# A change to a kernel

A Trainium2 kernel in raw Bass. Each change is traced through the code before it is run; then its result is given, and at the end why.

## The inputs

From the reference program:

~~~python
D_MODEL = 1024
BATCH = 1
SEQ = 512
DEPTH = 1
DEC_BATCH = 8
DEC_SEQ = 4
PAST_LEN = 2048
PAGE_SIZE = 128
DN_HEADS = 8
DN_HEAD_DIM = 128
DN_WIDTH = DN_HEADS * DN_HEAD_DIM
CONV_W = 4
DN_CONV_CH = 3 * DN_WIDTH
DN_CHUNK = 64
NSA_HEADS = 16
NSA_KV_HEADS = 2
NSA_GROUP = NSA_HEADS // NSA_KV_HEADS
NSA_HEAD_DIM = 64
NSA_WIDTH = NSA_HEADS * NSA_HEAD_DIM
NSA_KV_WIDTH = NSA_KV_HEADS * NSA_HEAD_DIM
CMP_BLOCK = 32
CMP_STRIDE = 16
CMP_RATIO = CMP_BLOCK // CMP_STRIDE
SLC_BLOCK = 64
N_SELECT = 16
WINDOW = 512
Q_BLOCK = 64
N_EXPERTS = 64
TOP_K = 6
N_GROUPS = 8
TOPK_GROUPS = 4
D_EXPERT = 256
D_SHARED = 256
ROUTED_SCALE = 2.5
MOE_BLOCK = 128
D_IN_PROJ = 4 * DN_WIDTH + 2 * DN_HEADS + NSA_WIDTH + 6 * NSA_KV_WIDTH + 3 * NSA_HEADS + 2 * D_MODEL
DEEPNORM_ALPHA = (2.0 * DEPTH) ** 0.25
DEEPNORM_BETA = (8.0 * DEPTH) ** -0.25
LN_EPS = 1e-5
RMS_EPS = 1e-6
NEG = -1e30
FORCE_BONUS = 1e6
F32 = jnp.float32
kernel_name = 'hybrid_gdn_nsa_moe_deepnorm_step'
~~~

The reference program's inputs, by name, type and shape:

~~~text
x_prompt: float32 [1, 512, 1024]
x_sample: float32 [8, 4, 1024]
cache_cmp_kv: float32 [1, 160, 128, 2, 2, 64]
cache_slc_kv: float32 [1, 160, 128, 2, 2, 64]
cache_win_kv: float32 [1, 8, 512, 2, 2, 64]
state_delta_S: float32 [1, 8, 8, 128, 128]
state_delta_conv: float32 [1, 8, 3, 3072]
page_table: int32 [8, 16]
w_in: float32 [1, 1024, 8000]
dn_conv_w: float32 [1, 4, 3072]
dn_A_log: float32 [1, 8]
dn_dt_bias: float32 [1, 8]
dn_norm_w: float32 [1, 128]
nsa_cmp_w1: float32 [1, 2, 2048, 64]
nsa_cmp_pos: float32 [1, 2, 32, 64]
nsa_cmp_w2: float32 [1, 2, 64, 64]
w_out: float32 [1, 1024, 1024]
ln1_g: float32 [1, 1024]
ln1_b: float32 [1, 1024]
w_router: float32 [1, 1024, 64]
b_router: float32 [1, 64]
w_exp_gate: float32 [1, 64, 1024, 256]
w_exp_up: float32 [1, 64, 1024, 256]
w_exp_down: float32 [1, 64, 256, 1024]
w_sh_gate: float32 [1, 1024, 256]
w_sh_up: float32 [1, 1024, 256]
w_sh_down: float32 [1, 256, 1024]
ln2_g: float32 [1, 1024]
ln2_b: float32 [1, 1024]
~~~

## The kernel

This version passes the check below. Parts that the changes do not touch are left out, as marked.

~~~python
from contextlib import ExitStack
import numpy as np
import concourse.bass as bass
from concourse import mybir
D = 1024
NP_TOK = 512
NB, NT = 8, 4
NS_TOK = NB * NT
NTOK = NP_TOK + NS_TOK
PAST, PAGE, NPOOL = 2048, 128, 160
NPG = PAST // PAGE
H, DH = 8, 128
# ... lines 13 to 15 left out
NE, DE = 64, 256
ALPHA = 2.0 ** 0.25
NEG = -1e30
P = 128
KD = D // P
NTILE = 5
# ... lines 22 to 24 left out
LEVELS = 7
# ... lines 26 to 30 left out
TOP_K = 6
# ... lines 32 to 43 left out
ORDER = (0, 1, 4, 2, 3)
PLACE = [ORDER.index(t) for t in range(NTILE)]
SAMPLE = PLACE[4]
# ... lines 47 to 133 left out
def build(nc, io):
# ... lines 135 to 139 left out
    with ctx:
        def sb(name, shape, dt=fp32):
            return ctx.enter_context(nc.sbuf_tensor(name, shape, dt))
        def sem(name):
            taken.append(nc.alloc_semaphore(name=f"{name}_{stage[0]}"))
            return taken[-1]
# ... lines 146 to 163 left out
        hT = sb("hT", [P, KD, NTOK])
# ... lines 165 to 176 left out
        banks = [ctx.enter_context(nc.psum_tensor(f"bank{i}", [P, 512], fp32)) for i in range(8)]
# ... lines 178 to 230 left out
        S = [b(P), b(P)]
# ... lines 232 to 321 left out
        flat = [v.rearrange("p k n -> p (k n)") for v in (xT, qT)]
# ... lines 323 to 355 left out
        CHUNKS = [(pair, br, c) for pair in range(4) for br, n in ((1, 1), (0, 4)) for c in range(n)]
        NCHUNK = len(CHUNKS)
        JOBS = [(pair, br) for pair in range(4) for br in (1, 0)]
        LAST_OF = [max(x for x in range(NCHUNK) if CHUNKS[x][0:2] == job) for job in JOBS]
        PFILLS = [(jb, k) for jb, (pair, br) in enumerate(JOBS) for k in range(2 if br else 5)]
        FILL_STEP, at_step, room = [], 0, 0
        for jb, k in PFILLS:
# ... lines 363 to 366 left out
            FILL_STEP.append(at_step)
# ... lines 368 to 373 stand in the diff
            pair, br, c = CHUNKS[x]
# ... lines 375 to 384 left out
        x1 = d(NTILE, D)
        lnw = d(2, D)
        R = d(NTILE, 3, NE)
        pos = d(NTILE, NE)
        slots = d(P)
# ... lines 390 to 393 left out
        lnst = d(4)
# ... lines 395 to 400 stand in the diff
        early_gu = [d(2 * KD * DE), d(2 * KD * DE)]
        early_down = d(2 * D)
        x1T = d(KD, NTOK)
# ... lines 404 to 418 left out
        wout = [v[:, 0:KD // 2 * D].rearrange("p (k n) -> p k n", n=D) for v in flat]
        kv_flat = kvt.rearrange("p t c -> p (t c)")
        hT_flat = hT.rearrange("p k n -> p (k n)")
        rt = [kv_flat[:, 2 * D + n * NTILE * NE:2 * D + (n + 1) * NTILE * NE].rearrange("p (t e) -> p t e", e=NE) for n in range(6)]
        xg = [hT_flat[:, n * D:(n + 1) * D] for n in range(3)]
        onehot = [hT_flat[:, 3 * D + n * NTILE * P:3 * D + (n + 1) * NTILE * P].rearrange("p (t s) -> p t s", s=P) for n in range(2)]
# ... lines 425 to 427 left out
        hidT = kv_flat[:, 3 * D + 2 * DE:3 * D + 3 * DE].rearrange("p (f n) -> p f n", f=2)
        shgu_flat = shgu.rearrange("p k n -> p (k n)")
        ewgu = early_gu + [flat[1][:, 0:2 * KD * DE], flat[0][:, 0:2 * KD * DE], x1T.rearrange("p k n -> p (k n)")[:, 0:2 * KD * DE]]
        ewgu = [v.rearrange("p (m k n) -> p m k n", m=2, k=KD) for v in ewgu]
        ewd = [early_down, kv_flat[:, 0:2 * D], lnw.rearrange("p a d -> p (a d)"), shgu_flat[:, 0:2 * D], shgu_flat[:, 2 * D:]]
        ewd = [v.rearrange("p (f n) -> p f n", f=2) for v in ewd]
        ys = [arena[:, room_at + n * D:room_at + (n + 1) * D] for n in range(2)]
        sums = arena[:, room_at + 2 * D:room_at + 2 * D + 3 * 64].rearrange("p (j n) -> p j n", j=3)
# ... lines 436 to 443 stand in the diff
        we_in = [nc.alloc_semaphore(name=f"we_in{i}") for i in range(EBUF)]
        wd_in = [nc.alloc_semaphore(name=f"wd_in{i}") for i in range(EBUF)]
        over_i = sb("over_i", [1, 1], mybir.dt.int32)
        x1_rows = nc.dram_tensor("x1_rows", (NTOK, D), fp32).ap()
        y_rows = nc.dram_tensor("y_rows", (NTOK * TOP_K, D), fp32).ap()
# ... lines 449 to 464 left out
        def tok(t):
            return (t * P, P if t < 4 else NS_TOK)
# ... lines 467 to 549 left out
        y_banked = sem("y_banked")
# ... lines 551 to 563 left out
        o_banked = sem("o_banked")
# ... lines 565 to 585 left out
        def _(sp):
            for t in (0, 2):
                sp.dma_start(xrow[:, t], io["x_prompt"][0, t * P:t * P + P]).then_inc(x_in[t], 16)
# ... lines 589 to 618 left out
            sp.dma_start(hb[:, 0, :], io["dn_dt_bias"][0:1, :].to_broadcast([P, H])).then_inc(misc_in, 16)
            sp.dma_start(hb[:, 1, :], io["dn_A_log"][0:1, :].to_broadcast([P, H])).then_inc(misc_in, 16)
# ... lines 621 to 682 left out
        def _(pe):
# ... lines 684 to 727 left out
            def filler(h):
                done = [0]
                def fill(m):
                    for e in range(done[0], done[0] + m):
                        n, r = divmod(e, 8)
                        half, k0 = r // 4, r % 4 * 2
# ... lines 734 to 763 left out
            def delta(h):
# ... lines 765 to 788 left out
                for c in range(NCH):
                    cs = slice(c * P, (c + 1) * P)
# ... lines 791 to 796 left out
                for c in range(NCH):
                    cs = slice(c * P, (c + 1) * P)
# ... lines 799 to 809 left out
                for lv in range(1, LEVELS):
                    n = h * (LEVELS - 1) + lv
                    whole = lv < LEVELS - 1
# ... lines 813 to 915 left out
        def _(sc):
# ... lines 917 to 931 left out
            def save_kv(t):
                n = P if t < 4 else NS_TOK
                lo, hi = (banks[4 + (2 * t + half) % 4][64 * half * (t // 4):64 * half * (t // 4) + n] for half in range(2))
# ... lines 935 to 1093 left out
        def _(pool):
# ... lines 1095 to 1115 left out
            for h in range(H):
# ... lines 1117 to 1131 left out
                nc.gpsimd.tensor_tensor(vn8[0:32], vn[0:32, 4:5, :].to_broadcast([32, NB, P]),
                                        rows_s[:, :].rearrange("p (b o) -> p b o", o=1).to_broadcast([32, NB, P]), ALU.mult).then_inc(vn8_ready, 1)
                ends(h + 1)
        @block.vector
        def _(dve):
# ... lines 1137 to 1140 left out
            chunks = lambda ap: ap.rearrange("p (c i) -> p c i", c=4)
# ... lines 1142 to 1160 left out
            def conv_act(h, lo, hi, signal):
                if h == H:
                    return
                dve.wait_ge(ey_ready, 2 * h + (1 if hi < 3 else 2))
# ... lines 1165 to 1337 left out
        qd_banked = sem("qd_banked")
# ... lines 1339 to 1345 stand in the diff
        c_banked = sem("c_banked")
# ... lines 1347 to 1381 left out
        def _(sp):
            sp.dma_start(page_all[:, :], io["page_table"].rearrange("(o b) p -> o (b p)", o=1).to_broadcast([P, NB * NPG])).then_inc(ids_in, 16)
# ... lines 1384 to 1427 left out
            for pair in (2, 3):
                sp.wait_ge(pvx_banked, END_FILL[2 * (pair - 2)] + 1)
# ... lines 1430 to 1437 stand in the diff
            for n in range(ATT_BLOCKS):
# ... lines 1439 to 1641 left out
            def chunk_values(f):
# ... lines 1643 to 1651 left out
                else:
                    x = CHUNKS.index((pair, br, k))
                    for r in range(4):
                        for b2 in range(2):
# ... lines 1656 to 1661 stand in the diff
            last.then_inc(c_turned, 1)
# ... lines 1663 to 1674 left out
            for x in range(NSTEP_S):
                if x < NCHUNK:
                    chunk_scores(x)
                if x + 2 < NCHUNK:
                    turn_keys(x + 2)
# ... lines 1680 to 1693 stand in the diff
            step = Steps(sc, act_step)
# ... lines 1695 to 1808 left out
        def _(pool):
# ... lines 1810 to 1814 left out
            for n in range(4 * NB):
# ... lines 1816 to 1820 left out
                nc.gpsimd.indirect_dma_start(out=pages[n % QUADS], out_offset=None, in_=cmp_quads,
                                             in_offset=bass.IndirectOffsetOnAxis(ap=quad_i[:, n:n + 1], axis=0),
# ... lines 1823 to 1842 left out
            def gather(pair, c):
                n = slot_of(pair, c)
                for b2 in range(2):
                    k = (2 * pair + b2) * 4 + c
                    nc.gpsimd.indirect_dma_start(out=slots_kv[n][:, b2], out_offset=None, in_=slc_quads,
                                                 in_offset=bass.IndirectOffsetOnAxis(ap=quad_i[:, k:k + 1], axis=0),
# ... lines 1849 to 1891 left out
        def _(dve):
# ... lines 1893 to 2090 left out
            mine = lambda v: v[:, :, NP_TOK:].rearrange("p k (a n) -> p k a n", a=4)
            step(V.tensor_tensor(mine(mgB), banks[2][:, 0:256].rearrange("p (a k n) -> p k a n", a=4, k=KD), mine(mgB), ALU.mult))
            step(V.tensor_tensor(hT[:, :, NP_TOK:], hT[:, :, NP_TOK:], mgB[:, :, NP_TOK:], ALU.add))
# ... lines 2094 to 2099 stand in the diff
        o_banked = sem("o_banked")
        res_ready = sem("res_ready")
# ... lines 2102 to 2106 left out
        x1t_ready = sem("x1t_ready")
# ... lines 2108 to 2110 left out
        mask_ready = sem("mask_ready")
# ... lines 2112 to 2121 left out
        y_out = [sem("y_out0"), sem("y_out1")]
# ... lines 2123 to 2131 left out
        gu_banked = sem("gu_banked")
# ... lines 2133 to 2136 left out
        y_banked = sem("y_banked")
# ... lines 2138 to 2160 left out
        over_ys_ready = sem("over_ys_ready")
        rows_done = sem("rows_done")
        banks_done = sem("banks_done")
# ... lines 2164 to 2169 stand in the diff
        sum_saved = sem("sum_saved")
# ... lines 2171 to 2175 left out
        block = block_ctx.enter_context(nc.Block())
        NTURN = len(TURNS)
# ... lines 2178 to 2185 stand in the diff
        def columns(t):
            return [(i, FIRST[t] + i, slice(i * LIGHT, i * LIGHT + LIGHT) if len(TURNS[t]) == 2 else slice(0, P))
# ... lines 2188 to 2192 left out
        PASSES = (NTOK + P - 1) // P - 1
        def for_each_expert(eng, expert, before=None):
# ... lines 2195 to 2202 left out
        LAST = (4, 0, 1, 2, 3)
        PARTED = 3
        SHARED_FROM = 12
        def chunk_of(q, j):
            return 3 * (q - 1) + j + 2 if q else j
# ... lines 2208 to 2210 left out
        def sum_bank(q, half):
# ... lines 2212 to 2221 stand in the diff
            sp.dma_start(tokens, io["tokens"].rearrange("p (t c) -> p t c", c=2)).then_inc(r_in, 16)
            sp.dma_start(slots, io["slots"]).then_inc(r_in, 16)
# ... lines 2224 to 2226 left out
            sp.dma_start(rank64, io["rank64"]).then_inc(r_in, 16)
# ... lines 2228 to 2233 stand in the diff
            for t in ORDER:
                t0, n = tok(t)
                sp.wait_ge(x1_ready, PLACE[t] + 1)
                sp.dma_start(x1_rows[t0:t0 + n], x1[0:n, t]).then_inc(x1_out, 16)
            sp.wait_ge(order_saved, 1)
            for i in range(FIXED, NE - 2):
                which = bass.ds(sp.value_load(order[0:1, RANKS[i]:RANKS[i] + 1], min_val=0, max_val=NE - 1), 1)
                if i >= EBUF:
                    sp.wait_ge(gu_banked, TURN_OF[i - EBUF] + 1)
# ... lines 2243 to 2245 left out
                if i >= EBUF:
                    sp.wait_ge(y_banked, TURN_OF[i - EBUF] + 1)
                load_down(sp, i, which)
            both = [(i, bass.ds(sp.value_load(order[0:1, RANKS[i]:RANKS[i] + 1], min_val=0, max_val=NE - 1), 1)) for i in (NE - 2, NE - 1)]
            for i, which in both:
                sp.wait_ge(gu_banked, TURN_OF[i - EBUF] + 1)
                load_gate_up(sp, i, which)
            for i, which in both:
                sp.wait_ge(y_banked, TURN_OF[i - EBUF] + 1)
                load_down(sp, i, which)
            for m, name in enumerate(("ln2_g", "ln2_b")):
                sp.dma_start(late_ln[:, m], io[name].to_broadcast([P, D])).then_inc(ln2_in, 16)
# ... lines 2258 to 2269 stand in the diff
                r0 = NP_TOK * TOP_K + j * P
                sp.dma_start(chunks[j][0:n, 0], y_rows[r0:r0 + n]).then_inc(chunk_in[j], 16)
# ... lines 2272 to 2277 stand in the diff
                dst = io["out0"][0, t * P:(t + 1) * P] if t < 4 else io["out1"].rearrange("b t d -> (b t) d")
                sp.dma_start(dst, x1[0:tok(t)[1], t]).then_inc(out_done, 16)
            sp.wait_ge(out_done, 16 * NTILE)
        @block.gpsimd
        def _(pool):
            def gather(t):
# ... lines 2284 to 2287 left out
                nc.gpsimd.indirect_dma_start(out=xg[t % 3], out_offset=None, in_=x1_rows,
                                             in_offset=bass.IndirectOffsetOnAxis(ap=rows_i[:, t % 5, 0:1], axis=0),
                                             bounds_check=NTOK - 1, oob_is_err=False).then_inc(xg_in[t % 3], 16)
            def scatter(t):
                pool.wait_ge(ys_a, t + 1)
                pool.wait_ge(ys_v, t + 1)
                pool.sem_inc(pool_turns, 1)
# ... lines 2295 to 2313 stand in the diff
                nc.gpsimd.indirect_dma_start(out=xg[0], out_offset=None, in_=x1_rows,
                                             in_offset=bass.IndirectOffsetOnAxis(ap=rows_i[:, 0, 0:1], axis=0),
                                             bounds_check=NTOK - 1, oob_is_err=False).then_inc(over_xg_in, 16)
# ... lines 2317 to 2323 stand in the diff
            for_each_expert(pool, expert)
            pool.sem_inc(rows_done, 1)
        @block.tensor
        def _(pe):
# ... lines 2328 to 2345 stand in the diff
                t0, n = tok(t)
                pe.wait_ge(x1_ready, PLACE[t] + 1)
                for half in range(2):
                    i = 2 * PLACE[t] + half
                    if i >= 2:
                        pe.wait_ge(x1t_ready, i - 1)
                    for k in range(4):
                        last = tr(banks[4 + half][:, k * P:k * P + n], x1[0:n, t, (4 * half + k) * P:(4 * half + k + 1) * P], ident[0:n, 0:n])
                    last.then_inc(x1t_banked, 1)
            def logits(t):
                t0, n = tok(t)
                pe.wait_ge(x1t_ready, 2 * PLACE[t] + 2)
# ... lines 2358 to 2362 left out
            def shared_in(part, up, f, k0=0, k1=KD):
                cs = PARTS[part]
                n = cs.stop - cs.start
                bank = banks[(UP_BANK if up else GATE_BANK)[part][f]]
                for k in range(k0, k1):
                    last = mm(bank[:, 0:n], shgu[:, k, up * DE + f * P:up * DE + f * P + P], x1T[:, k, cs], start=(k == 0), stop=(k == KD - 1))
                if k1 == KD:
                    last.then_inc(s_up_banked if up else s_gate_banked, 1)
            def shared_down(t):
                tile, c = shared_of(t)
                t0, n = tok(tile)
# ... lines 2374 to 2385 stand in the diff
                    c = chunk_of(q, j)
                    pe.wait_ge(chunk_in[c], 16)
# ... lines 2388 to 2394 stand in the diff
                if t >= 1:
                    pe.wait_ge(list_ready, t)
                for n in range(NTILE):
                    for i, _, cols in columns(t):
                        last = mm(banks[7][cols, 0:3], onehot[t % 2][:, n, cols], rsel[t % 2][:, n, 3 * i:3 * i + 3],
# ... lines 2400 to 2406 left out
            def gate_up(t):
# ... lines 2408 to 2413 left out
                for k in range(KD):
# ... lines 2415 to 2434 stand in the diff
            logits(2)
            project(3, 1, 4, KD)
            pe.wait_ge(sh_in, 48)
            shared_in(0, 0, 0)
            shared_in(0, 0, 1)
            turn_rows(3)
            pe.wait_ge(res_ready, 10)
            shared_in(0, 1, 0, 0, 2)
            logits(3)
            def loads(u):
                mm(banks[5][0:NE, 0:1], mask[:, u], ones[:, 0:1], start=(u == 0), stop=(u == 4))
                return mm(banks[6][:, 0:NE], ones[:, :], mask[:, u], start=(u == 0), stop=(u == 4))
            def ahead_of(p):
                for u in range(p + 1):
# ... lines 2449 to 2460 stand in the diff
            pe.wait_ge(perm_ready, 2)
            mm(banks[6][0:1, 384:448], rank64[0:NE, 2 * NE + 1:2 * NE + 2], rk[2][0:NE], start=True, stop=True)
# ... lines 2463 to 2471 stand in the diff
            shared_in(1, 1, 0)
            make_list(1)
            shared_in(1, 1, 1)
# ... lines 2475 to 2478 left out
            for t in range(NTURN):
# ... lines 2480 to 2504 left out
                last.then_inc(y_banked, 1)
# ... lines 2506 to 2529 left out
            pe.wait_ge(ys_a, NTURN)
            pe.wait_ge(ys_v, NTURN)
# ... lines 2532 to 2541 stand in the diff
            actv = nc.scalar.activation
            score = rt[0]
            def save_turned(t):
                t0, n = tok(t)
                for half in range(2):
                    sc.wait_ge(x1t_banked, 2 * PLACE[t] + half + 1)
                    actv(x1T[:, 4 * half:4 * half + 4, t0:t0 + n], banks[4 + half][:, :].rearrange("p (k n) -> p k n", k=4)[:, :, 0:n],
                         ACT.Copy).then_inc(x1t_ready, 1)
            def exponents(a, b):
                sc.wait_ge(lg_banked, b)
                if a == 0:
                    sc.wait_ge(sc_zeroed, 1)
                for t in ORDER[a:b]:
                    actv(score[0:tok(t)[1], PLACE[t]], logits_of(t), ACT.Exp, scale=-1.0).then_inc(sc_exp, 1)
# ... lines 2556 to 2561 stand in the diff
                actv(xgT[:, 0:4], banks[0][:, :].rearrange("p (k n) -> p k n", k=4), ACT.Copy).then_inc(xt_saved_a, 1)
            def deviation(t):
                n = tok(t)[1]
                sc.wait_ge(var_ready, PLACE[t] + 1)
# ... lines 2566 to 2571 left out
            save_turned(4)
# ... lines 2573 to 2582 stand in the diff
            shared_gates(1, 1)
            save_rows(0)
            for t in range(NTURN):
                sc.wait_ge(gu_banked, t + 1)
# ... lines 2587 to 2592 left out
                if t >= 1:
                    sc.wait_ge(y_banked, t)
                actv(hidT, banks[3][:, 0:2 * P].rearrange("p (f n) -> p f n", f=2), ACT.Copy).then_inc(ht_saved, 1)
                sc.wait_ge(y_banked, t + 1)
                if t >= 2:
                    sc.wait_ge(y_out[t % 2], scattered(t - 2))
                actv(ys[t % 2][:, 0:512], banks[4][:, :], ACT.Copy).then_inc(ys_a, 1)
# ... lines 2600 to 2608 left out
            for q, t in enumerate(LAST):
                n = tok(t)[1]
# ... lines 2611 to 2613 left out
        def _(dve):
            step = Steps(dve, dve_step)
            V = nc.vector
# ... lines 2617 to 2632 stand in the diff
                nt = b - a
                dve.wait_ge(sc_exp, exps)
                sc_, se = score[:, a:b], sel_[:, a:b]
                step(V.tensor_scalar(sc_, sc_, 1.0, None, ALU.add))
                step(V.reciprocal(sc_, sc_))
                step(V.tensor_tensor(se, sc_, brow.rearrange("p (o e) -> p o e", o=1).to_broadcast([P, nt, NE]), ALU.add))
                eight = se.rearrange("p t (g j) -> p (t g) j", j=8)
                cut = lambda v, at, n: v.rearrange("p t e -> p (t e)")[:, at:at + nt * G * n].rearrange("p (t j) -> p t j", j=n)
                hi4, lo4 = cut(tmp, 0, 4), cut(tmp2, 0, 4)
                hi2, lo2 = cut(pre, 0, 2), cut(pre, 80, 2)
                mid2, mid1 = cut(pre, 160, 2), cut(pre, 240, 1)
                first, second = cut(tmp, 160, 1), cut(tmp2, 160, 1)
                step(V.tensor_tensor(hi4, eight[:, :, 0:4], eight[:, :, 4:8], ALU.max))
                step(V.tensor_tensor(lo4, eight[:, :, 0:4], eight[:, :, 4:8], ALU.min))
                step(V.tensor_tensor(hi2, hi4[:, :, 0:2], hi4[:, :, 2:4], ALU.max))
                step(V.tensor_tensor(mid2, hi4[:, :, 0:2], hi4[:, :, 2:4], ALU.min))
                step(V.tensor_tensor(lo2, lo4[:, :, 0:2], lo4[:, :, 2:4], ALU.max))
                step(V.tensor_tensor(lo2, lo2, mid2, ALU.max))
                step(V.tensor_tensor(first, hi2[:, :, 0:1], hi2[:, :, 1:2], ALU.max))
                step(V.tensor_tensor(mid1, hi2[:, :, 0:1], hi2[:, :, 1:2], ALU.min))
                step(V.tensor_tensor(second, lo2[:, :, 0:1], lo2[:, :, 1:2], ALU.max))
                step(V.tensor_tensor(second, second, mid1, ALU.max))
                g_ = gs[:, a:b].rearrange("p t (g o) -> p (t g) o", o=1)
                step(V.tensor_tensor(g_, first, second, ALU.add))
                wide = gs[:, a:b].rearrange("p t (o i) -> p t o i", o=1).to_broadcast([P, nt, G, G])
                tall = gs[:, a:b].rearrange("p t (j o) -> p t j o", o=1).to_broadcast([P, nt, G, G])
                above, equal = gr[0][:, a:b], gr[1][:, a:b]
                step(V.tensor_tensor(above, wide, tall, ALU.is_gt))
                step(V.tensor_tensor(equal, wide, tall, ALU.is_equal))
                step(V.tensor_tensor(equal, equal, before8.rearrange("p (o j) i -> p o j i", o=1).to_broadcast([P, nt, G, G]), ALU.mult))
                step(V.tensor_tensor(above, above, equal, ALU.add))
                step(V.tensor_reduce(gs[:, a:b], above, AX.X, ALU.add))
                step(V.tensor_scalar(gs[:, a:b], gs[:, a:b], 3.5, NEG, ALU.is_gt, ALU.mult))
                step(V.tensor_tensor(eight, eight, g_.to_broadcast([P, nt * G, 8]), ALU.add))
# ... lines 2667 to 2669 left out
            def best_experts(a, b):
                nt = b - a
                se, more, same, n_ = sel_[:, a:b], tmp[:, a:b], tmp2[:, a:b], cnt[:, a:b]
                for t in range(a, b):
                    step(V.max(v8[:, t], sel_[:, t]))
                sixth = v8[:, a:b, TOP_K - 1:TOP_K].to_broadcast([P, nt, NE])
                step(V.tensor_tensor(more, se, sixth, ALU.is_gt))
                step(V.tensor_reduce(n_, more, AX.X, ALU.add))
                step(V.tensor_scalar(n_, n_, -1.0, float(TOP_K), ALU.mult, ALU.add))
                step(V.tensor_tensor(same, se, sixth, ALU.is_equal))
                running(pre, tmp2, a, b)
                step(V.tensor_tensor(pre[:, a:b], pre[:, a:b], n_.rearrange("p (t o) -> p t o", o=1).to_broadcast([P, nt, NE]), ALU.is_le))
                step(V.tensor_tensor(same, same, pre[:, a:b], ALU.mult))
                whole = slice(a, SAMPLE) if a <= SAMPLE < b else slice(a, b)
                step(V.tensor_tensor(mask[:, whole], tmp[:, whole], tmp2[:, whole], ALU.add), mask_ready)
                rest = slice(0, NS_TOK)
                if a <= SAMPLE < b:
                    step(V.tensor_tensor(mask[rest, SAMPLE], tmp[rest, SAMPLE], tmp2[rest, SAMPLE], ALU.add), mask_ready)
            def shared_products(part):
                cs = PARTS[part]
                for f in range(2):
                    dve.wait_ge(s_up_banked, 2 * part + f + 1)
                    dve.wait_ge(s_sg_ready, 2 * part + f + 1)
# ... lines 2693 to 2706 left out
            def keep_list(t):
                dve.wait_ge(list_banked, t + 1)
                V.tensor_scalar(lempty[:, t % 5], banks[7][:, 0:2], 0.0, 1e5, ALU.is_equal, ALU.mult).then_inc(empty_ready, 1)
# ... lines 2710 to 2712 left out
            def save_rows(t):
                dve.wait_ge(xt_banked, t + 1)
# ... lines 2715 to 2721 stand in the diff
            dve.wait_ge(r_in, 144)
            step(V.tensor_copy(R[:, :, 0], tokens[:, :, 0:1].to_broadcast([P, NTILE, NE])))
# ... lines 2724 to 2734 stand in the diff
            step(V.tensor_tensor(mine[0:NE], banks[5][0:NE, 0:1], rank64[0:NE, 2 * NE:2 * NE + 1], ALU.add))
            step(V.tensor_copy(load, banks[6][:, 0:NE]))
            step(V.tensor_tensor(key, load, rank64[:, NE:2 * NE], ALU.add))
            step(V.scalar_tensor_tensor(same[0:NE], key[0:NE], mine[0:NE], rank64[0:NE, 0:NE], ALU.is_equal, ALU.mult))
            step(V.scalar_tensor_tensor(same[0:NE], key[0:NE], mine[0:NE], same[0:NE], ALU.is_gt, ALU.add))
            step(V.tensor_reduce(rcol[1][0:NE], same[0:NE], AX.X, ALU.add))
            step(V.tensor_scalar(perm[0:NE], slots[0:NE, 0:NE], 1.0, rcol[1][0:NE], ALU.subtract, ALU.is_equal), perm_ready)
# ... lines 2742 to 2768 left out
            for t in range(NTURN):
# ... lines 2770 to 2776 left out
                if t + 1 < NTURN:
                    save_rows(t + 1)
                if t + 3 < NTURN:
# ... lines 2780 to 2785 stand in the diff
                V.tensor_copy(ys[t % 2][:, 512:], banks[5][:, :]).then_inc(ys_v, 1)
                if shared_of(t):
                    tile, c = shared_of(t)
                    n = tok(tile)[1]
                    cs = slice(c * 256, c * 256 + 256)
                    dve.wait_ge(shared_banked, t - SHARED_FROM + 1)
# ... lines 2792 to 2798 stand in the diff
            def expert(e, n):
                V.tensor_tensor(onehot[0], slots.rearrange("p (o s) -> p o s", o=1).to_broadcast([P, NTILE, P]),
                                pos[:, :, bass.ds(e, 1)].to_broadcast([P, NTILE, P]), ALU.is_equal).then_inc(over_onehot_ready, 1)
                dve.wait_ge(over_list_banked, n)
                V.tensor_scalar(lempty[:, 0], banks[7][:, 0:2], 0.0, 1e5, ALU.is_equal, ALU.mult).then_inc(over_empty_ready, 1)
# ... lines 2804 to 2807 left out
# ... lines 2808 to 2815 stand in the diff
            dve.wait_ge(over_pos_moved, 1)
            V.tensor_scalar(pos, pos, float(P - LIGHT), None, ALU.add).then_inc(over_pos_shifted, 1)
# ... lines 2818 to 2820 left out
            for q, t in enumerate(LAST):
                n = tok(t)[1]
                dve.wait_ge(sum_banked, q + 1)
                dve.wait_ge(shared_saved, 4 * NTILE)
                for half in range(2):
                    cs = slice(half * 512, half * 512 + 512)
                    p0 = 0 if q else 64 * half
# ... lines 2828 to 2850 left out
    arrays, io = {}, {}
# ... lines 2852 to 2855 left out
        io[name] = nc.dram_tensor(f"in_{name}", v.shape, mybir.dt.from_np(v.dtype), kind="ExternalInput").ap()
# ... lines 2857 to 2861 left out
~~~

## The check

Each version is built for the chip and then run in the instruction-level simulator with its race detector on. The run must end, and the outputs must be finite and agree with the reference within bounds. A version can fail by a data race, a semaphore race, a deadlock, NaN or inf, wrong values, a read of memory that it has not written, or a refusal by the build. The simulator fills memory that was never written with NaN and refuses most reads of bytes that still belong to an earlier tile. The race detector takes semaphore waits and drains, with what follows from them, as order. Queue order serves between TensorE's matmuls and transposes, except in the row-tile case below; on another engine it does not order a compute instruction's write after an earlier compute instruction's read, whatever the distance. It also counts as data races, when nothing orders them, two engines on one PSUM bank and 32-partition quadrant, reads included; two matmuls from different row tiles of one tiling mode into one bank and quadrant; and two Pool instructions in which different Q7 cores both read or both write the same 16 partitions, the cores being counted from each operand's start partition. A wait on an engine's compute instruction covers its earlier compute instructions. Most reads of SBUF or PSUM bytes last written under another tensor's name are refused, padding included.

## Change 1, to the kernel above

~~~diff
--- before.py
+++ after.py
@@ -368,6 +368,7 @@
             room -= 1
         END_FILL = [max(f for f in range(len(PFILLS)) if PFILLS[f][0] == jb) for jb in range(8)]
         NSTEP_S = FILL_STEP[-1] + 1
+        FIRST_PIECES = {len(PFILLS) - 5 + n: (4 + n, 5 + n) for n in range(5)}
         def slot_of(pair, c):
             return (4 * pair + c) % 8
         def rows_of(x, b2, r):
@@ -395,6 +396,7 @@
         rsel = [d(NTILE, 6), d(NTILE, 6)]
         lgate = d(5, 1)
         lempty = d(5, 2)
+        last_id = d(1)
         hsT = d(2, NTOK)
         shd = d(2, D)
         keep_d = d.at
@@ -436,8 +438,12 @@
         assert room_at + 2 * D + 3 * 64 <= ARENA
         late_ln = ewd[EBUF - 1]
         x1T_flat = x1T.rearrange("p k n -> p (k n)")
-        chunks = [v[:, n * 2 * D:(n + 1) * 2 * D] for v in (flat[0], hT_flat, flat[1], x1T_flat, early_gu[0], early_gu[1]) for n in range(2)]
-        chunks += [early_down, kv_flat[:, 0:2 * D]]
+        pieces_of = lambda v: [v[:, n * 2 * D:(n + 1) * 2 * D] for n in range(2)]
+        chunks = pieces_of(early_gu[0]) + pieces_of(early_gu[1]) + pieces_of(x1T_flat) + [early_down, kv_flat[:, 0:2 * D], hT_flat[:, D:3 * D]]
+        READY_CHUNKS = len(chunks)
+        chunks += pieces_of(flat[1]) + pieces_of(flat[0]) + [lnw.rearrange("p a d -> p (a d)")]
+        places_last = onehot[1]
+        zero_row = hsT.rearrange("p f n -> p (f n)")[:, 0:D]
         chunks = [v.rearrange("p (g n) -> p g n", g=2) for v in chunks]
         rows_i = sb("rows_i", [P, 5, 2], mybir.dt.int32)
         order = sb("order", [1, NE], mybir.dt.int32)
@@ -1339,7 +1345,8 @@
         qd_ready = sem("qd_ready")
         slot_in = [sem(f"slot_in{n}") for n in range(8)]
         win_in = [sem(f"win_in{n}") for n in range(2)]
-        wout_in = sem("wout_in")
+        wout_in = [sem("wout_in0"), sem("wout_in1")]
+        first_banked = sem("first_banked")
         gate_out = sem("gate_out")
         kn_saved = sem("kn_saved")
         new_banked = sem("new_banked")
@@ -1430,8 +1437,9 @@
                 recent_rows(pair)
             for n, c in ((1, 1), (0, 3)):
                 sp.wait_ge(pvx_banked, fill_of(2, c) + 1)
-                sp.dma_start(wout[n], io["w_out"][0].rearrange("(n k p) e -> n p k e", n=2, p=P)[n]).then_inc(wout_in, 16)
-            sp.wait_ge(wout_in, 32)
+                sp.dma_start(wout[n], io["w_out"][0].rearrange("(n k p) e -> n p k e", n=2, p=P)[n]).then_inc(wout_in[n], 16)
+            for n in range(2):
+                sp.wait_ge(wout_in[n], 16)
         @block.tensor
         def _(pe):
             mm, tr = nc.tensor.matmul, nc.tensor.transpose
@@ -1656,6 +1664,15 @@
                             last = mm(banks[6][halves[b2], 0:P], PTr[f % 3][:, r, halves[b2]], rows_of(x, b2, r)[:, P:256],
                                       start=(k == 0 and r == 0), stop=False)
                 last.then_inc(pvx_banked, 1)
+            def first_tile(lo, hi):
+                for piece in range(lo, hi):
+                    r, half = piece // 8, piece // 4 % 2
+                    k = (4 if piece < 8 else 0) + piece % 4
+                    if piece in (0, 8):
+                        pe.wait_ge(wout_in[1 - r], 16)
+                    last = mm(banks[half][:, :], hT[:, k, 0:P], wout[k // 4][:, k % 4, half * 512:half * 512 + 512], start=(k == 4), stop=(k == 3))
+                    if piece == 15:
+                        last.then_inc(first_banked, 1)
             pe.wait_ge(c_ready, 1)
             for pair in range(4):
                 last = tr(banks[5][0:NCMP_S, pair * P:pair * P + P], Sc[:, pair], ident[:, :])
@@ -1680,14 +1697,22 @@
                 for f in range(len(PFILLS)):
                     if FILL_STEP[f] == x:
                         turn_probs(f)
+                        if f in FIRST_PIECES:
+                            first_tile(*FIRST_PIECES[f])
                         if f >= 1:
                             chunk_values(f - 1)
+                if x == NCHUNK:
+                    first_tile(0, 4)
+            first_tile(9, 10)
             chunk_values(len(PFILLS) - 1)
+            first_tile(10, 12)
             pe.wait_ge(on_saved, 9)
             for pair in range(4):
                 for par in range(2):
                     last = mm(banks[2][halves[par], pair * 64:pair * 64 + 64], orow[:, pair], o_perm[:, par], start=True, stop=True)
             last.then_inc(of_banked, 1)
+            first_tile(12, 16)
+            pe.wait_ge(first_banked, 1)
         @block.scalar
         def _(sc):
             actv = nc.scalar.activation
@@ -2094,6 +2119,8 @@
         block_ctx.close()
         end_block()
         dve_step = sem("dve_step")
+        x0_in = sem("x0_in")
+        ln_in = sem("ln_in")
         d_in = sem("d_in")
         r_in = sem("r_in")
         sh_in = sem("sh_in")
@@ -2164,6 +2191,10 @@
         ln2_in = sem("ln2_in")
         chunk_in = [sem(f"chunk_in{i}") for i in range(14)]
         sums_in = sem("sums_in")
+        zero_ready = sem("zero_ready")
+        zero_out = sem("zero_out")
+        id_ready = sem("id_ready")
+        last_ready = sem("last_ready")
         shared_banked = sem("shared_banked")
         shared_saved = sem("shared_saved")
         sum_banked = sem("sum_banked")
@@ -2178,8 +2209,8 @@
         SPLIT = 2 * P
         PARTS = (slice(0, SPLIT), slice(SPLIT, NTOK))
         GATE_BANK, UP_BANK = ((2, 3), (4, 5)), ((0, 1), (2, 3))
-        BATCHES = ((0, 3), (3, 4), (4, 5))
-        RES_BANKS = [2 * (PLACE[t] % 2) for t in range(NTILE)]
+        BATCHES = ((0, 3), (3, NTILE))
+        RES_BANKS = (0, 2, 0, 2)
         def logits_of(t):
             n, p = tok(t)[1], PLACE[t]
             return (banks[6] if p < BATCHES[0][1] else banks[7])[0:n, p * NE:(p + 1) * NE]
@@ -2212,10 +2243,11 @@
             return banks[(2 * q + half) % 8]
         @block.sync
         def _(sp):
-            sp.dma_start(x1[:, 0:4, :], io["x_prompt"][0].rearrange("(t p) d -> p t d", p=P)).then_inc(d_in, 16)
+            sp.dma_start(x1[:, 0], io["x_prompt"][0, 0:P]).then_inc(x0_in, 16)
+            for n, name in enumerate(("ln1_g", "ln1_b")):
+                sp.dma_start(lnw[:, n], io[name].to_broadcast([P, D])).then_inc(ln_in, 16)
+            sp.dma_start(x1[:, 1:4, :], io["x_prompt"][0, P:].rearrange("(t p) d -> p t d", p=P)).then_inc(d_in, 16)
             sp.dma_start(x1[0:NS_TOK, 4, :], io["x_sample"].rearrange("b t d -> (b t) d")).then_inc(d_in, 16)
-            for n, name in enumerate(("ln1_g", "ln1_b")):
-                sp.dma_start(lnw[:, n], io[name].to_broadcast([P, D])).then_inc(d_in, 16)
             sp.dma_start(wr, io["w_router"][0].rearrange("(k p) n -> p k n", p=P)).then_inc(r_in, 16)
             sp.dma_start(brow, io["b_router"].to_broadcast([P, NE])).then_inc(r_in, 16)
             sp.dma_start(before8, io["before8"].rearrange("p (a b) -> p a b", a=G)).then_inc(r_in, 16)
@@ -2228,6 +2260,11 @@
             sp.dma_start(shgu[:, :, 0:DE], io["w_sh_gate"][0].rearrange("(k p) n -> p k n", p=P)).then_inc(sh_in, 16)
             sp.dma_start(shgu[:, :, DE:], io["w_sh_up"][0].rearrange("(k p) n -> p k n", p=P)).then_inc(sh_in, 16)
             sp.dma_start(shd, io["w_sh_down"][0].rearrange("(k p) n -> p k n", p=P)).then_inc(sh_in, 16)
+            sp.wait_ge(zero_ready, 1)
+            whole = NTOK * TOP_K // P
+            sp.dma_start(y_rows[0:whole * P].rearrange("(n p) d -> p n d", p=P),
+                         zero_row.rearrange("p (o d) -> p o d", o=1).to_broadcast([P, whole, D])).then_inc(zero_out, 16)
+            sp.dma_start(y_rows[whole * P:], zero_row[0:NTOK * TOP_K - whole * P]).then_inc(zero_out, 16)
             for i in range(FIXED):
                 load_gate_up(sp, i, bass.ds(RANKS[i], 1))
                 load_down(sp, i, bass.ds(RANKS[i], 1))
@@ -2258,12 +2295,12 @@
             sp.dma_start(sums, io["sums"].rearrange("p (j n) -> p j n", j=3)).then_inc(sums_in, 16)
             def expert(e, n):
                 one = bass.ds(e, 1)
+                sp.wait_ge(y_banked, NTURN)
                 sp.dma_start(ewgu[0][:, 0], io["w_exp_gate"][0, one].rearrange("o (p k) n -> p (o k) n", p=P)).then_inc(over_w_in, 16)
                 sp.dma_start(ewgu[0][:, 1], io["w_exp_up"][0, one].rearrange("o (p k) n -> p (o k) n", p=P)).then_inc(over_w_in, 16)
                 sp.dma_start(ewd[0], io["w_exp_down"][0, one].rearrange("o (p f) n -> p (o f) n", p=P)).then_inc(over_w_in, 16)
                 sp.wait_ge(over_y_banked, n)
                 sp.sem_inc(over_sp_turns, 1)
-            sp.wait_ge(y_banked, NTURN)
             for_each_expert(sp, expert)
             sp.wait_ge(rows_done, 1)
             for j, n in ((0, P), (1, NS_TOK * TOP_K - P)):
@@ -2272,6 +2309,10 @@
             for q in range(1, NTILE):
                 mine = y_rows[LAST[q] * P * TOP_K:(LAST[q] + 1) * P * TOP_K].rearrange("(g j p) d -> p j g d", g=2, j=PARTED)
                 for j in range(PARTED):
+                    if chunk_of(q, j) == READY_CHUNKS:
+                        sp.wait_ge(gu_banked, NTURN)
+                    if chunk_of(q, j) == READY_CHUNKS + 4:
+                        sp.wait_ge(y_banked, NTURN)
                     sp.dma_start(chunks[chunk_of(q, j)], mine[:, j]).then_inc(chunk_in[chunk_of(q, j)], 16)
             for q, t in enumerate(LAST):
                 sp.wait_ge(out_ready, q + 1)
@@ -2295,19 +2336,21 @@
                 nc.gpsimd.indirect_dma_start(out=y_rows, out_offset=bass.IndirectOffsetOnAxis(ap=rows_i[:, t % 5, 1:2], axis=0),
                                              in_=ys[t % 2], in_offset=None,
                                              bounds_check=NTOK * TOP_K - 1, oob_is_err=False).then_inc(y_out[t % 2], 16)
-            pool.wait_ge(o_banked, NTILE)
+            nc.gpsimd.memset(zero_row, 0.0).then_inc(zero_ready, 1)
+            pool.wait_ge(o_banked, NTILE - 1)
             for u in range(3):
                 nc.gpsimd.memset(xg[u], 0.0).then_inc(xg_zeroed, 1)
             pool.wait_ge(xg_zeroed, 3)
             pool.wait_ge(x1_out, 16 * NTILE)
             for t in range(3):
                 gather(t)
-            for t in range(NTURN):
+            pool.wait_ge(zero_out, 32)
+            for t in range(NTURN - 1):
                 if t + 3 < NTURN:
                     gather(t + 3)
                 scatter(t)
             for u in range(2):
-                pool.wait_ge(y_out[u], 16 * ((NTURN + 1 - u) // 2))
+                pool.wait_ge(y_out[u], 16 * ((NTURN - u) // 2))
             def expert(e, n):
                 pool.wait_ge(over_list_ready, n)
                 pool.sem_inc(over_pool_turns, 1)
@@ -2317,7 +2360,7 @@
                 pool.wait_ge(over_ys_ready, n)
                 pool.sem_inc(over_pool_turns, 1)
                 nc.gpsimd.indirect_dma_start(out=y_rows, out_offset=bass.IndirectOffsetOnAxis(ap=rows_i[:, 0, 1:2], axis=0),
-                                             in_=ys[0], in_offset=None,
+                                             in_=ys[1], in_offset=None,
                                              bounds_check=NTOK * TOP_K - 1, oob_is_err=False).then_inc(over_y_out, 16)
                 pool.wait_ge(over_y_out, n * 16)
                 pool.sem_inc(over_pool_turns, 1)
@@ -2328,18 +2371,17 @@
             mm, tr = nc.tensor.matmul, nc.tensor.transpose
             def project(t, half, k0=0, k1=KD):
                 t0, n = tok(t)
-                if PLACE[t] >= 2 and half == 0 and k0 == 0:
-                    pe.wait_ge(res_ready, 2 * (PLACE[t] - 1))
+                if t >= 2 and half == 0 and k0 == 0:
+                    pe.wait_ge(res_ready, 2 * PLACE[t - 2] + 2)
                 for k in range(k0, k1):
                     last = mm(banks[RES_BANKS[t] + half][0:n, :], hT[:, k, t0:t0 + n], wout[k // 4][:, k % 4, half * 512:half * 512 + 512],
                               start=(k == 0), stop=(k == KD - 1))
                 if half and k1 == KD:
                     last.then_inc(o_banked, 1)
             def project_sample():
-                pe.wait_ge(res_ready, 2 * (SAMPLE - 1))
                 for k in range(KD):
-                    for half in range(2):
-                        last = mm(banks[RES_BANKS[4] + half][64 * half:64 * half + NS_TOK, :], hT[:, k, NP_TOK:], wout[k // 4][:, k % 4, half * 512:half * 512 + 512],
+                    for part in range(4):
+                        last = mm(banks[7][32 * part:32 * part + NS_TOK, 0:256], hT[:, k, NP_TOK:], wout[k // 4][:, k % 4, part * 256:part * 256 + 256],
                                   start=(k == 0), stop=(k == KD - 1))
                 last.then_inc(o_banked, 1)
             def turn_rows(t):
@@ -2374,12 +2416,17 @@
                 for f in range(2):
                     last = mm(banks[3][0:n, 256:512], hsT[:, f, t0:t0 + n], shd[:, f, c * 256:c * 256 + 256], start=(f == 0), stop=(f == 1))
                 last.then_inc(shared_banked, 1)
+            def add_last(q):
+                t0, n = tok(LAST[q])
+                for half in range(2):
+                    p0 = 0 if q else 64 * half
+                    mm(sum_bank(q, half)[p0:p0 + n, :], places_last[:, LAST[q], 0:n], ys[(NTURN - 1) % 2][:, half * 512:half * 512 + 512], start=True, stop=False)
             def add_sample():
                 for j, n in ((0, P), (1, NS_TOK * TOP_K - P)):
                     pe.wait_ge(chunk_in[j], 16)
                     for half in range(2):
                         last = mm(sum_bank(0, half)[64 * half:64 * half + NS_TOK, :], sums[0:n, j, 0:NS_TOK], chunks[j][0:n, 0, half * 512:half * 512 + 512],
-                                  start=(j == 0), stop=(j == 1))
+                                  start=False, stop=(j == 1))
                 last.then_inc(sum_banked, 1)
             def add_rows(q):
                 for j in range(PARTED):
@@ -2388,7 +2435,7 @@
                     for half in range(2):
                         for g in range(2):
                             last = mm(sum_bank(q, half)[64 * g:64 * g + 64, :], sums[:, j], chunks[c][:, g, half * 512:half * 512 + 512],
-                                      start=(j == 0), stop=(j == PARTED - 1))
+                                      start=False, stop=(j == PARTED - 1))
                 last.then_inc(sum_banked, 1)
             def make_list(t):
                 pe.wait_ge(onehot_ready, t + 1)
@@ -2415,20 +2462,20 @@
                     for _, i, cols in columns(t):
                         last = mm(banks[2 + 4 * (t % 2)][cols, :], xgT[:, k, cols], ewgu[i % EBUF][:, :, k], start=(k == 0), stop=(k == KD - 1))
                 last.then_inc(gu_banked, 1)
-            project(0, 0)
-            project(0, 1)
             project(1, 0)
             project(1, 1)
+            project_sample()
             turn_rows(0)
-            project_sample()
+            project(2, 0, 0, 4)
             logits(0)
+            project(2, 0, 4, KD)
             turn_rows(1)
-            project(2, 0, 0, 4)
+            turn_rows(4)
+            project(2, 1, 0, 4)
             logits(1)
-            turn_rows(4)
-            project(2, 0, 4, KD)
+            pe.wait_ge(res_ready, 6)
             logits(4)
-            project(2, 1)
+            project(2, 1, 4, KD)
             project(3, 0)
             turn_rows(2)
             project(3, 1, 0, 4)
@@ -2449,12 +2496,15 @@
                     last = mm(banks[7][:, p * NE:(p + 1) * NE], (tri if u == p else ones)[:, :], mask[:, u], start=(u == 0), stop=(u == p))
                 return last
             mask = rt[5]
-            pe.wait_ge(mask_ready, 3)
-            for u in range(4):
+            pe.wait_ge(mask_ready, 2)
+            for u in range(3):
                 loads(u)
             shared_in(0, 1, 0, 2, KD)
-            shared_in(0, 1, 1, 0, 5)
-            pe.wait_ge(mask_ready, 4)
+            shared_in(0, 1, 1)
+            pe.wait_ge(x1t_ready, 2 * NTILE)
+            shared_in(1, 0, 0, 0, 5)
+            pe.wait_ge(mask_ready, 3)
+            loads(3)
             loads(4).then_inc(cnt_banked, 1)
             for p in range(3):
                 ahead_of(p)
@@ -2463,9 +2513,7 @@
             mm(banks[6][:, 448:512], ones[0:NE, :], rk[3][0:NE], start=True, stop=True).then_inc(order_banked, 1)
             ahead_of(3)
             ahead_of(4).then_inc(pos_banked, 1)
-            shared_in(0, 1, 1, 5, KD)
-            pe.wait_ge(x1t_ready, 2 * NTILE)
-            shared_in(1, 0, 0)
+            shared_in(1, 0, 0, 5, KD)
             shared_in(1, 0, 1)
             make_list(0)
             pe.wait_ge(s_sg_ready, 2)
@@ -2532,10 +2580,14 @@
             for_each_expert(pe, expert)
             pe.wait_ge(banks_done, 1)
             pe.wait_ge(sums_in, 16)
+            pe.wait_ge(last_ready, NTILE)
+            for q in range(4):
+                add_last(q)
             add_sample()
             for q in range(1, NTILE):
-                if q == 4:
+                if q == 3:
                     pe.wait_ge(sum_saved, 2)
+                    add_last(4)
                 add_rows(q)
         @block.scalar
         def _(sc):
@@ -2556,6 +2608,8 @@
             def shared_gates(part, f):
                 cs = PARTS[part]
                 sc.wait_ge(s_gate_banked, 2 * part + f + 1)
+                if part == 0 and f == 0:
+                    sc.wait_ge(zero_out, 32)
                 actv(hsT[:, f, cs], banks[GATE_BANK[part][f]][:, 0:cs.stop - cs.start], ACT.Silu).then_inc(s_sg_ready, 1)
             def save_rows(t):
                 sc.wait_ge(xt_banked, t + 1)
@@ -2573,10 +2627,9 @@
             exponents(0, 3)
             deviation(2)
             save_turned(2)
-            exponents(3, 4)
             deviation(3)
             save_turned(3)
-            exponents(4, 5)
+            exponents(3, 5)
             shared_gates(0, 0)
             shared_gates(0, 1)
             shared_gates(1, 0)
@@ -2617,16 +2670,27 @@
             score, sel_, tmp, tmp2, pre, mask = rt
             def norm(t):
                 n = tok(t)[1]
-                dve.wait_ge(o_banked, PLACE[t] + 1)
-                for half in range(2):
-                    cs = slice(half * 512, half * 512 + 512)
-                    p0 = 64 * half if t == 4 else 0
-                    step(V.scalar_tensor_tensor(x1[0:n, t, cs], x1[0:n, t, cs], ALPHA, banks[RES_BANKS[t] + half][p0:p0 + n, :], ALU.mult, ALU.add), res_ready)
+                if t:
+                    dve.wait_ge(d_in, 32)
+                    dve.wait_ge(o_banked, PLACE[t])
+                else:
+                    dve.wait_ge(x0_in, 16)
+                if t < 4:
+                    for half in range(2):
+                        cs = slice(half * 512, half * 512 + 512)
+                        step(V.scalar_tensor_tensor(x1[0:n, t, cs], x1[0:n, t, cs], ALPHA, banks[RES_BANKS[t] + half][0:n, :], ALU.mult, ALU.add), res_ready)
+                else:
+                    for part in range(4):
+                        cs = slice(part * 256, part * 256 + 256)
+                        step(V.scalar_tensor_tensor(x1[0:n, t, cs], x1[0:n, t, cs], ALPHA, banks[7][32 * part:32 * part + n, 0:256], ALU.mult, ALU.add),
+                             res_ready if part % 2 else None)
                 for half in range(2):
                     step(V.bn_stats(bnst[0:n, half], x1[0:n, t, half * 512:half * 512 + 512]))
                 step(V.bn_aggr(lnst[0:n, 0:2], bnst[0:n]), var_ready)
                 dve.wait_ge(std_ready, PLACE[t] + 1)
                 step(V.reciprocal(lnst[0:n, 2:3], lnst[0:n, 3:4]))
+                if t == 0:
+                    dve.wait_ge(ln_in, 32)
                 step(V.scalar_tensor_tensor(x1[0:n, t], x1[0:n, t], lnst[0:n, 0:1], lnw[0:n, 0], ALU.subtract, ALU.mult))
                 step(V.scalar_tensor_tensor(x1[0:n, t], x1[0:n, t], lnst[0:n, 2:3], lnw[0:n, 1], ALU.mult, ALU.add), x1_ready)
             def best_groups(a, b, exps):
@@ -2715,7 +2779,6 @@
                 V.tensor_copy(xgT[:, 4:8], banks[1][:, :].rearrange("p (k n) -> p k n", k=4)).then_inc(xt_saved_v, 1)
             step(V.memset(mask[:, SAMPLE], 0.0))
             step(V.memset(score[:, SAMPLE], 0.0), sc_zeroed)
-            dve.wait_ge(d_in, 16 * 4)
             norm(0)
             norm(1)
             norm(4)
@@ -2724,11 +2787,9 @@
             best_groups(0, 3, 3)
             norm(2)
             best_experts(0, 3)
-            best_groups(3, 4, 4)
             norm(3)
-            best_experts(3, 4)
-            best_groups(4, 5, 5)
-            best_experts(4, 5)
+            best_groups(3, NTILE, 5)
+            best_experts(3, NTILE)
             dve.wait_ge(cnt_banked, 1)
             key, same, perm, caps, load = rk
             mine = rcol[0]
@@ -2780,6 +2841,11 @@
                     if t >= 2:
                         dve.wait_ge(y_out[t % 2], scattered(t - 2))
                     keep_list(t + 3)
+                if t + 3 == NTURN - 1:
+                    V.tensor_copy(last_id, banks[7][:, 0:1]).then_inc(id_ready, 1)
+                    dve.wait_ge(id_ready, 1)
+                    for n in range(NTILE):
+                        V.tensor_scalar(places_last[:, n], slots, float(n * P), last_id, ALU.add, ALU.is_equal).then_inc(last_ready, 1)
                 dve.wait_ge(y_banked, t + 1)
                 if t >= 2:
                     dve.wait_ge(y_out[t % 2], scattered(t - 2))
@@ -2792,7 +2858,7 @@
                     V.scalar_tensor_tensor(x1[0:n, tile, cs], x1[0:n, tile, cs], ALPHA, banks[3][0:n, 256:512], ALU.mult, ALU.add).then_inc(shared_saved, 1)
             def next_slots(r):
                 for u in range(2):
-                    dve.wait_ge(y_out[u], 16 * ((NTURN + 1 - u) // 2))
+                    dve.wait_ge(y_out[u], 16 * ((NTURN - u) // 2))
                 V.tensor_scalar(pos, pos, float(-P), None, ALU.add).then_inc(over_pos_moved, 1)
                 dve.wait_ge(over_pos_moved, r + 2)
                 dve.sem_inc(over_dve_turns, 1)
@@ -2808,8 +2874,8 @@
                 dve.wait_ge(over_list_ready, n)
                 V.scalar_tensor_tensor(hid, sg, lgate[:, 0], banks[2][:, DE:], ALU.mult, ALU.mult).then_inc(over_h_ready, 1)
                 dve.wait_ge(over_y_banked, n)
-                V.tensor_copy(ys[0][:, 0:512], banks[4][:, :])
-                V.tensor_copy(ys[0][:, 512:], banks[5][:, :]).then_inc(over_ys_ready, 1)
+                V.tensor_copy(ys[1][:, 0:512], banks[4][:, :])
+                V.tensor_copy(ys[1][:, 512:], banks[5][:, :]).then_inc(over_ys_ready, 1)
                 dve.wait_ge(over_y_out, n * 16)
                 dve.sem_inc(over_dve_turns, 1)
             V.tensor_tensor(pos, pos, capb.rearrange("p (o e) -> p o e", o=1).to_broadcast([P, NTILE, NE]), ALU.subtract).then_inc(over_pos_moved, 1)
~~~

### Trace

1. Hunks in order.
   - FIRST_PIECES: fills map to pieces of the tile-0 output projection.
   - `last_id = d(1)`: a new column. The `chunks` list is rebuilt; `places_last = onehot[1]`, and `zero_row` lies in `hsT`.
   - `wout_in` is split in two; `first_banked` is new; SP waits on both halves.
   - `first_tile` puts tile 0 in banks 0 and 1 in the previous block, spread over the fill loop.
   - New semaphores: x0_in, ln_in, zero_ready, zero_out, id_ready, last_ready.
   - BATCHES becomes ((0,3),(3,5)). RES_BANKS becomes (0, 2, 0, 2).
   - SP loads x1[:,0] and lnw first, zero-fills y_rows, and reads chunks back with finer waits.
   - Pool zeroes `zero_row`, expects NTILE-1 on o_banked, and scatters NTURN-1 turns. Overflow uses ys[1].
   - PE: new `project` wait, sample in bank 7, `add_last`, start=False sums, and a reordered schedule.
   - ACT: a zero_out wait, and exponents(3,5) last.
   - DVE: `norm`, the batch order, and last_id/places_last.

2. `chunks` count: 2+2+2 pieces, early_down, kv_flat and hT_flat[:, D:3*D] make READY_CHUNKS = 9. Two, two and lnw make 14. chunk_of(4,2) = 9+2+2 = 13, the last index. hT_flat has 8*544 = 4352 columns, and 3*1024+2*640 = 4352, so onehot[1] is clear of chunk 8.

3. Are the ready chunks read into buffers still in use? `rows_done` follows Pool's y_out waits for all turns but the last, so only the last turn can be unfinished. Experts 62 and 63 take slots 2 and 3 (flat[1], flat[0], ewd[2] = lnw), and these chunks wait on gu_banked or y_banked NTURN. For chunk 8, DVE runs `save_rows(t + 1)` before `ys_v` of turn t, so the last turn's transposes precede the scatter of turn NTURN-2. This holds if TURNS does not place 61 or lower in the last turn; that line is left out.

4. y_out counts: (NTURN-u)//2. With NTURN = 37, u=0 covers even turns 0..34, which is 18, and u=1 covers 1..35, which is 18. Both match the scatters made. `scattered(t - 2)` reaches NTURN-3 at most. Closed.

5. Zero rows: 544*6 = 3264, whole = 25, and 64 rows remain. Pool's memset precedes the DMA by zero_ready. ACT waits `zero_out, 32` before its first write of hsT, and Pool waits 32 before its first scatter. Closed.

6. o_banked: project(1), the sample, project(2) and project(3) give 1, 2, 3, 4. PLACE = [0,1,3,4,2], and `dve.wait_ge(o_banked, PLACE[t])` asks 1, 2, 3, 4 for tiles 1, 4, 2, 3. Closed. res_ready reaches 2, 4, 6, 8, 10 in the order 0, 1, 4, 2, 3; the sample gives two, on parts 1 and 3.

7. Bank 7: the sample result is in columns 0:256, in four quadrants. logits(2), p=3, goes to bank 7 columns 192:256. PE passes `pe.wait_ge(res_ready, 6)` before logits(4), hence before logits(2). Closed.

8. Reuse of the residual banks by `project`. RES_BANKS[2] = 0: project(2) waits res_ready 2*PLACE[0]+2 = 2, so tile 0 has been read. RES_BANKS[3] = 2: project(3) waits 2*PLACE[1]+2 = 4, so tile 1 has been read. Closed for the projections.

9. Who writes banks 2 and 3 after project(3)? The printed PE order is `logits(2)`, `project(3, 1, 4, KD)`, `pe.wait_ge(sh_in, 48)`, `shared_in(0, 0, 0)`, `shared_in(0, 0, 1)`, `turn_rows(3)`, `pe.wait_ge(res_ready, 10)`.
   `shared_in(0, 0, f)` has up = 0 and part = 0, so its bank is GATE_BANK[0][f], which is bank 2 for f=0 and bank 3 for f=1. Its body has no wait.
   Tile 3's residual product is in banks RES_BANKS[3]+half = 2 and 3 as well.

10. Was that so before? The old RES_BANKS was 2*(PLACE%2). PLACE[3] = 4 gave tile 3 banks 0 and 1, and tile 2 had banks 2 and 3. logits(2) waits x1t_ready 2*3+2 = 8, which implies tile 2's norm was done, so banks 2 and 3 were free. The wait for 10 guarded banks 0 and 1 before `shared_in(0, 1, 0, 0, 2)`. The new constant swaps the two tiles, but the order of the shared gates and the wait stays.

11. Does some other wait order tile 3's read before `shared_in(0, 0, 0)`? The reader is norm(3): `dve.wait_ge(o_banked, PLACE[t])` = 4, met only when project(3,1,4,KD) ends, then scalar_tensor_tensor from banks[2] and banks[3], raising res_ready to 9 and 10. On PE, the highest res_ready wait before the gates is 6 by its own line, or 8 by implication through x1t_ready 8. Nothing orders the DVE read before the PE write.

12. Effect: PE starts `shared_in` with start=True on bank 2, partitions 0..127, columns 0..255, just after project(3) ends, while DVE becomes able to read bank 2, columns 0..511. The Trainium skill's PSUM page says that two engines on one bank and quadrant collide and must be semaphore-guarded by bank and quadrant. DVE first has norm(2) and best_experts(0,3) in its program, so the overwrite may also precede the read and corrupt tile 3. The detector needs only that no wait orders the two.

13. Remaining places. `loads(0..2)` write bank 5, and logits(3) before them waits x1t_ready 10, so ACT's copies of bank 5 are over. `shared_in(1, 0, 0, 0, 5)` writes bank 4, also after x1t_ready 10. mask_ready is 2 after the first batch and 3 after the second, as waited.
    Waits on ACT and DVE: exponents(3,5) needs lg_banked 5, best_groups(3,5,5) needs sc_exp 5, and norm(3) comes earlier. No cycle.

14. `first_tile`: pieces 0..7 take k=4..7 with wout[1], pieces 8..15 take k=0..3 with wout[0]; start is at k=4 and stop at k=3. The pieces run 0-4, 4-9, 9-10, 10-12, 12-16, each once. Whether banks 0 and 1 are free at x == NCHUNK rests on the left-out body of `chunk_scores`; a fault there would most likely be a bank race too.

15. `add_last` opens sum banks 0..7 after banks_done and last_ready 5. add_last(4) reuses banks 0 and 1 after sum_saved 2. The start=False sums then add where its bits are set. last_id is ordered by id_ready, and places_last is written after the last list is banked. No fault seen.

16. Weighing: the finding of steps 9 to 12 is present on every schedule, since no semaphore lies between the DVE reads of banks 2 and 3 for tile 3 and the PE writes of the shared gate. Wrong values for tile 3 may follow, but the race would be reported first. The forecast is a data race on PSUM banks 2 and 3.

Verdict before the run: it fails with a data race (chance of passing: 4 in 100).

### Result

The version failed with a data race.

~~~text
PsumBankConflict: PSUM bank conflict (core 0): DVE READ(bank2) and the earlier PE WRITE(bank2) both use PSUM bank 2, partitions 0-31, and nothing orders them: the earlier instruction is PE instruction #4087 and engine DVE is only synchronized with PE instructions through #4086.
Prior Instruction I-12326 :  PE Matmult wait:S[sh_in_2]>=48 out=[dt.float32@bank2_set:[[512, 128], [1, 256]]] in=[dt.float32@arena_set+26652:[[37400, 128], [1, 256]], dt.float32@arena_set+31004:[[37400, 128], [1, 128]]] start_tensor_calc=True stop_tensor_calc=False tile_size=(128, 128) tile_position=(0, 0) 
Current Instruction I-15322 : DVE TensorScalarPtr wait:S[o_banked_2]>=4 out=[dt.float32@arena_set+7424:[[37400, 128], [1, 512]]] in=[dt.float32@arena_set+7424:[[37400, 128], [1, 512]], 1.189207115002721, dt.float32@bank2_set:[[512, 128], [1, 512]]] op0=AluOpType.mult reverse0=False op1=AluOpType.add reverse1=False apply_transpose=False is_tensor_scalar_addr=False is_scalar_tensor_tensor=True is_tensor_tensor_scan=False negate_second_output=False  update:S[res_ready_2]++1
~~~

## Trying a fix

Steps 9 to 12 found this fault. PE #4087 is the first matmul of `shared_in(0, 0, 0)`, with `sh_in` 48 and columns 0 to 255. The DVE reader, waiting for `o_banked` 4, is `norm(3)`. Moving the wait for `res_ready` 10 ahead of both gates covers banks 2 and 3.

~~~diff
--- before.py
+++ after.py
@@ -2483,8 +2483,8 @@
             project(3, 1, 4, KD)
             pe.wait_ge(sh_in, 48)
+            pe.wait_ge(res_ready, 10)
             shared_in(0, 0, 0)
             shared_in(0, 0, 1)
             turn_rows(3)
-            pe.wait_ge(res_ready, 10)
             shared_in(0, 1, 0, 0, 2)
             logits(3)
~~~

`res_ready` 9 and 10 follow the DVE reads of banks 2 and 3, so both gate writes become ordered. The later up projection stays covered. No cycle forms: `norm(3)` reaches those counts with `o_banked` 4 and earlier logits and transposes, all issued before the moved wait. The remaining risk is a second fault in the last turn's sum, the readback buffers or left-out lines, which the early stop could have hidden. Chance of passing: 80 in 100.

The patched version passed the check.

The run confirms that the moved wait closes the conflict and that no second fault shows in the simulator; the patched version was not run on a chip. The patch cures the fault: both part-0 gates now follow DVE's reads of tile 3's residual. It gives up the overlap of those gates with `best_experts(0, 3)` and the start of `norm(3)`. The rest of the change stays.

## Why change 1 failed

The rule comes from the message and from the Trainium skill's PSUM page: guard by bank and quadrant. Before the change banks 2 and 3 held tile 2, already read when `logits(2)` passed `x1t_ready` 8. That page says overlapping accesses raise an error, and an early gate would overwrite the residual. So a chip could go wrong too, depending on timing (not run).

The trace in hindsight. The forecast was right. Steps 9 to 11 decided it. Step 4 assumes "NTURN = 37", which is not printed; an even count gives matching scatters as well. Step 12 counts `norm(2)` among the work that DVE may still have ahead of it when the gate starts; `logits(2)` stands before the gates and its wait for `x1t_ready` 8 implies that `norm(2)` has ended, so of the two only `best_experts(0, 3)` can remain. The race is the same. Step 3 rests on the left-out `TURNS`, and step 14 on the left-out `chunk_scores`. The failing run stopped at the conflict, so it does not settle step 3; the patched version keeps those lines and passed, so on the simulator they hold.

To carry over. When a change reassigns which PSUM bank holds which tile, look up for each later writer of those banks the wait that covers the new tile's reader, and check that it stands before that writer, not after it.
